# A change to a kernel

A Trainium2 kernel in raw Bass. Each change is traced through the code before it is run; then its result is given, and at the end why.

## The inputs

From the reference program:

~~~python
D_MODEL = 1024
BATCH = 1
SEQ = 256
DEPTH = 2
GRID_W = 64
CTX_LEN = 256
EPS = 1e-6
ROPE_BASE = 10000.0
ATTN_BLOCK = 128
A_HEADS = 4
A_DK = 128
A_DV = 128
A_WIDTH = A_HEADS * A_DK
HGRN_CHUNK = 16
B_HEADS = 4
B_HALF = 64
B_DV = 2 * B_HALF
B_WIDTH = B_HEADS * B_DV
EVEN_IN = 5 * A_WIDTH + 3 * B_WIDTH
C_HEADS = 16
C_KV_HEADS = 4
C_HEAD_DIM = 64
C_WINDOW = 128
ODD_IN = (C_HEADS + 2 * C_KV_HEADS) * C_HEAD_DIM
N_EXPERTS = 16
N_GROUPS = 4
EXPERTS_PER_GROUP = N_EXPERTS // N_GROUPS
TOP_K = 2
D_EXPERT = 1024
MOE_BLOCK = 128
N_EVEN = (DEPTH + 1) // 2
N_ODD = DEPTH // 2
F32 = jnp.float32
DEPTH_2 = 1
F_GROUP_W = 128
F_WIDTH = D_MODEL // 2
F_GROUPS = F_WIDTH // F_GROUP_W
D_INNER = (3 * D_MODEL) // 2
SSD_HEAD_DIM = 64
SSD_HEADS = D_INNER // SSD_HEAD_DIM
SSD_GROUPS = 4
D_STATE = 128
CONV_W = 3
CHUNK = 128
CONV_CH = D_INNER + 2 * SSD_GROUPS * D_STATE
N_BRANCH = 2
P_IN = F_WIDTH + D_INNER + CONV_CH + 2 * SSD_HEADS + N_BRANCH * D_MODEL
EC_FACTOR = 2
def setup_inputs(seed=0):
    out = dict(first_inputs(seed))
    for name, value in second_inputs(seed + 1).items():
        if name != "x":
            out[name + "_2"] = value
    return out
def setup_inputs(seed=0):
    import zlib
    import numpy as np
    out = dict(_drawn_inputs(seed))
    spreads = {}
    factors = {'hgrn_lb_logits': 3.872,
     'hgrn_onorm_g': 3.215,
     'swa_sink': 8.0,
     'norm_ffn_post_2': 4.029,
     'd_skip_2': 2.953}
    for name, (base, spread) in spreads.items():
        noise = np.random.default_rng([zlib.crc32(name.encode()), seed]).standard_normal(out[name].shape)
        drawn = base * np.exp(spread * noise) if base else spread * noise
        out[name] = __import__('jax').numpy.asarray(drawn.astype(out[name].dtype))
    for name, factor in factors.items():
        out[name] = (out[name] * factor).astype(out[name].dtype)
    return out
~~~

## The kernel

This version passes the check below. Parts that the changes do not touch are left out, as marked.

~~~python
import math
import numpy as np
import concourse.bass as bass
from concourse import mybir
P = 128
D = 1024
NS = 5
SLOT = 8 * 512
F32 = mybir.dt.float32
U32 = mybir.dt.uint32
I32 = mybir.dt.int32
F32R = mybir.dt.float32r
# ... lines 13 to 26 left out
def constants():
# ... lines 28 to 57 left out
    for n, b in enumerate((16, 8, 4, 2, 1)):
        for d, (even, odd) in enumerate(((near, t32), (t32, near))):
# ... lines 60 to 76 left out
        self.sem, self.base, self.step = sem, base, step
# ... lines 78 to 82 left out
    def new(self, name, by, step=1):
        idle = self.idle.setdefault(by, [])
        if idle:
            sem, base = idle.pop(0)
        else:
            self.made += 1
            sem, base = self.nc.alloc_semaphore(f"{name}_{self.made}"), 0
        sig = Sig(sem, base, step)
        sig.by = by
        return sig
    def retire(self, total, *sigs):
        for s in sigs:
            self.idle[s.by].append((s.sem, s.base + s.step * total))
class Steps:
    def __init__(self, eng, sem):
        self.eng, self.sem, self.n = eng, sem, 0
# ... lines 99 to 104 left out
    def settle(self, ins):
        self.add(ins)
        self.eng.wait_ge(self.sem, self.n)
class Pieces:
    def __init__(self):
        self.rows, self.at = [], {}
        self.slot, self.use, self.prev, self.order, self.count = [], [], [], [], {"pe": 0, "dve": 0}
    def add(self, key, src, by, k=8, width=512):
        self.at[key] = len(self.rows)
# ... lines 114 to 116 left out
    def place(self, slots, start, end, extra=(), once=(), first=0, going=None):
        uses = {}
        for s in self.slot:
            uses[s] = uses.get(s, 0) + 1
        free = [(s, None) for s in slots]
        going = start if going is None else going
        for n in range(start, end):
            if n == first:
                free += [(s, None) for s in extra]
            if not free:
                while self.slot[going] in once:
                    going += 1
                free.append((self.slot[going], going))
                going += 1
            s, before = free.pop(0)
            self.slot.append(s)
            self.prev.append(before)
            self.use.append(uses.get(s, 0))
            uses[s] = uses.get(s, 0) + 1
def program(nc, I, out):
    pe, dve, act, pool, sp = nc.tensor, nc.vector, nc.scalar, nc.gpsimd, nc.sync
    S = Signals(nc)
    vs = Steps(dve, nc.alloc_semaphore("vector_step"))
# ... lines 140 to 152 left out
    def tile(name, words, at, dt=F32, parts=P):
        placed[0] += 1
        return nc.alloc_sbuf_tensor_at(f"{name}_{placed[0]}", [parts, words], dt, offset=low + 4 * at)[:, :]
# ... lines 156 to 162 left out
    X = fixed("X", 4 * D).rearrange("p (c d) -> p c d", c=4)
    MOD = fixed("MOD", D, parts=12)
# ... lines 165 to 171 left out
    SQ = fixed("SQ", D, mybir.dt.bfloat16, room=D // 2)
# ... lines 173 to 178 left out
    def bank(i, n=1):
        return PS[:, i * 512:(i + n) * 512]
    def room(name, words, at, dt=F32, parts=P):
        assert at + words <= ROOM, (name, at + words)
        return tile(name, words, A0 + at, dt, parts)
    def chunked(a, c):
        return a.rearrange("p (c n) -> p c n", c=c)
# ... lines 186 to 193 left out
    XP = nc.dram_tensor("XP", [XROWS, D], F32).ap()
    YP = nc.dram_tensor("YP", [XROWS, D], F32).ap()
    M0 = nc.dram_tensor("M0", [12, D], F32).ap()
    M1 = nc.dram_tensor("M1", [12, D], F32).ap()
    M2 = nc.dram_tensor("M2", [12, D], F32).ap()
    HD = nc.dram_tensor("HD", [P, 8 * 512], F32).ap()
    def mm(o, l, r, start, stop, **kw):
        return pe.matmul(o, l, r, start=start, stop=stop, **kw)
    W = Pieces()
# ... lines 203 to 220 left out
    def add_half_rows(key, w):
        for h in range(2):
            W.add(key + (h,), cols(w, 0, k0=512 * h, k=4, width=D), "dve", k=4, width=D)
# ... lines 224 to 236 left out
    for e in range(16):
        for m, h in PAIRS:
            W.add((1, e, m, h), cols(moe[m][1, e], 0, k0=512 * h, k=4, width=D), "pe", k=4, width=D)
# ... lines 240 to 256 left out
    moe2 = len(W.rows)
    last_experts = {"g": I["w_e_gate_2"], "u": I["w_e_up_2"], "d": I["w_e_down_2"]}
    for g in range(4):
        for m in "gud":
            for e0 in (4 * g, 4 * g + 2):
                for h in range(2):
                    for e in (e0, e0 + 1):
                        W.add((2, e, m, h), cols(last_experts[m][0, e], 0, k0=512 * h, k=4, width=D), "pe", k=4, width=D)
    end2 = len(W.rows)
# ... lines 266 to 272 stand in the diff
    cut_low = S.new("cut_low", "dve")
    unit_done = S.new("unit_done", "pe")
    wide_slots = {}
    def piece(key):
        n = W.at[key]
        s, (_, _, k, width) = W.slot[n], W.rows[n]
        a = ring_t[:, s * SLOT:(s + 1) * SLOT] if s < NS else wide_slots[s]
        return chunked(a[:, 0:k * width], k), n
    def piece_unit(key, q):
        n = W.at[key]
# ... lines 283 to 290 left out
    def add_units(pairs):
        for key, q in pairs:
            last_unit[W.at[key]] = len(units)
# ... lines 294 to 307 left out
    def sync_pieces(start, end):
        for n in range(start, end):
            src, by, k, width = W.rows[n]
            before = W.prev[n]
            if before is not None and W.rows[before][1] == "pe":
                sp.wait_ge(*consumed(before))
            elif before is not None:
                sp.wait_ge(*cut_low(last_unit[before]))
            dst, _ = piece(next_key[n])
            sp.dma_start(dst, src).then_inc(landed(n)[0], 16)
    next_key = {n: key for key, n in W.at.items()}
    class Cut:
        def __init__(self, first, n, bufs, source=None, sigs=None):
            self.first, self.n, self.bufs = first, n, bufs
            self.source = source
            self.high, self.low, self.done = sigs or (cut_high, cut_low, unit_done)
        def weights(self, i):
            if self.source:
                return self.source(i)
            return piece_unit(*units[self.first + i])
        def through(self, i):
            return self.done(self.first + i)
        def scalar(self, i):
# ... lines 331 to 334 left out
            if i >= len(self.bufs):
                act.wait_ge(*self.done(self.first + i - len(self.bufs)))
            act.copy(self.bufs[i % len(self.bufs)][0], w).then_inc(self.high.sem, 1)
        def vector(self, i):
# ... lines 339 to 342 left out
            dve.wait_ge(*self.high(self.first + i))
            dve.tensor_tensor(low, w, high.bitcast(F32), ALU.subtract).then_inc(self.low.sem, 1)
        def tensor_T(self, i, outs, parts, q):
            h, l = (two(a) for a in self.bufs[i % len(self.bufs)])
            xh, xl = parts
            pe.wait_ge(*self.low(self.first + i))
            for j, o in enumerate(outs):
                sl = slice(j * P, (j + 1) * P)
                for c in range(2):
                    k = 2 * q + c
                    mm(o, h[:, c, sl], xh[:, k, :], k == 0, False)
                    mm(o, h[:, c, sl], xl[:, k, :], False, False)
                    last = mm(o, l[:, c, sl], xh[:, k, :], False, k == 7)
            last.then_inc(self.done.sem, 1)
        def tensor(self, i, outs, parts, q, first, last):
            h, l = (two(a) for a in self.bufs[i % len(self.bufs)])
            pe.wait_ge(*self.low(self.first + i))
            for o, (th, tl) in zip(outs, parts):
                for c in range(2):
                    s_, e_ = first and c == 0, last and c == 1
# ... lines 363 to 366 left out
        def tensor_row(self, i, outs, parts, k):
            h, l = (two(a) for a in self.bufs[i % len(self.bufs)])
            xh, xl = (a[:, k, :] for a in parts)
            pe.wait_ge(*self.low(self.first + i))
            for j, o in enumerate(outs):
                mm(o, xh, h[:, j, :], k == 0, False)
                mm(o, xh, l[:, j, :], False, False)
            for j, o in enumerate(outs):
# ... lines 375 to 380 left out
    def normed(chunks, shift, scale, U, HT, rs, squares, there=(), mod_there=()):
# ... lines 382 to 396 left out
        class stage:
            def scalar():
                if squares is not None:
                    for s in there:
                        act.wait_ge(*s)
                    for i, c in enumerate(chunks):
                        if i:
                            act.wait_ge(*squared(i - 1))
                        act.activation(squares, X[:, c, :], ACT.Square, accum_out=rs[:, i:i + 1]).then_inc(squared.sem, 1)
# ... lines 406 to 408 left out
                for i in range(1, n, 2):
                    act.mul(U[:, chunks[i], :], X[:, chunks[i], :], rs[:, i:i + 1]).then_inc(odd_made.sem, 1)
# ... lines 411 to 416 left out
            def vector_mean():
# ... lines 418 to 422 left out
                dve.tensor_scalar(rs[:, 0:n], rs[:, 0:n], 1.0 / D, EPS, ALU.mult, ALU.add).then_inc(meant.sem, 1)
# ... lines 424 to 426 left out
            def vector_rows():
# ... lines 428 to 430 left out
                for i in range(0, n, 2):
                    dve.tensor_scalar(U[:, chunks[i], :], X[:, chunks[i], :], rs[:, i:i + 1], None, ALU.mult).then_inc(even_made.sem, 1)
# ... lines 433 to 480 left out
    def to_all(src, n):
        return to_row(src).to_broadcast([P, n])
    h4 = lambda a: a.rearrange("p (h t) -> p h t", h=4)
    allc = (0, 1, 2, 3)
    mod_place = [room("mod_place", 1536, at) for at in (9984, 14336, 12032, 12032, 12032, 12032, 19456, 19456)]
# ... lines 486 to 495 left out
    for u, m in enumerate(MODS):
# ... lines 497 to 502 left out
    def mod_tiles(u):
        place = mod_place[u]
        return place[:, 0:512], place[0:12, 512:1024], place[0:6, 1024:1536]
    def mod_banks(u):
        return (bank(6), bank(7)) if u < 6 else (bank(7), bank(7))
    def mod_gpsimd(u):
        _, _, bias, gains, _, _, h = MODS[u]
        _, GB, br = mod_tiles(u)
        sl = slice(512 * h, 512 * h + 512)
# ... lines 512 to 518 left out
        pool.dma_start(br, bias.rearrange("(a b) -> a b", b=D)[:, sl]).then_inc(loaded.sem, 16)
        for row, g in gains:
            for r in range(2):
                pool.dma_start(GB[row + r:row + r + 1, :], to_row(g)[:, sl]).then_inc(loaded.sem, 16)
# ... lines 523 to 547 left out
    def mod_vector(u):
# ... lines 549 to 552 left out
        dve.wait_ge(*consumed(W.at[tag, js[-1], h]))
# ... lines 554 to 582 left out
    def front_sync():
# ... lines 584 to 587 left out
        sp.dma_start(X[:, 0:2, :], I["x"][0].rearrange("(c p) d -> p c d", p=P)).then_inc(x_in.sem, 16)
        sp.dma_start(X[:, 2:4, :], I["ctx"][0].rearrange("(c p) d -> p c d", p=P)).then_inc(x_in.sem, 16)
# ... lines 590 to 622 left out
    H = chunked(room("H", 4 * D, 0), 4)
# ... lines 624 to 661 left out
    def part_scalar(HT, HP, q):
        sl = slice(2 * q, 2 * q + 2)
        act.copy(HP[0][:, sl, :], HT[:, sl, :]).then_inc(part_high.sem, 1)
    def part_vector(HT, HP, q):
        sl = slice(2 * q, 2 * q + 2)
        dve.wait_ge(*part_high(q))
        dve.tensor_tensor(HP[1][:, sl, :], HT[:, sl, :], HP[0][:, sl, :].bitcast(F32), ALU.subtract).then_inc(part_low.sem, 1)
# ... lines 669 to 694 left out
    def project_a_vector():
# ... lines 696 to 721 left out
        for n in range(3):
# ... lines 723 to 726 left out
            if n == 0:
                vs.settle(dve.tensor_tensor(t8, lg[:, 0:8], lg[:, 8:16], ALU.max))
                vs.settle(dve.tensor_tensor(t8, t8, lg[:, 16:24], ALU.max))
                dve.tensor_tensor(l3, l3, t8.unsqueeze(1).to_broadcast([P, 3, 8]), ALU.subtract).then_inc(lb_taken.sem, 1)
# ... lines 731 to 800 left out
    def hgrn_vector(d):
# ... lines 802 to 804 left out
        end = 127 if d == 0 else 0
        qs, ks = halves(d)
        for step, c in enumerate(chunk_order(d)):
# ... lines 808 to 811 left out
            for i in range(10):
                if i < 7:
# ... lines 814 to 819 left out
                    dve.tensor_tensor(n2(es[l % 2]), n2(cum), r_, ALU.subtract).then_inc(R["diff"].sem, 1)
# ... lines 821 to 862 left out
            dve.tensor_tensor(h4(ee), h4(cum)[:, :, end:end + 1].to_broadcast([P, 4, P]), h4(cum),
                              ALU.subtract).then_inc(R["left"].sem, 1)
# ... lines 865 to 878 left out
    def hgrn_scalar(d):
        _, _, ee, kk, qq, A_, tA, Sf = hgrn_tiles[d]
        et, R = ets[d], recur[d]
        end = 127 if d == 0 else 0
# ... lines 883 to 894 left out
        for step, c in enumerate(chunk_order(d)):
# ... lines 896 to 915 left out
            for i in range(4):
                sl = slice(32 * i, 32 * i + 32)
# ... lines 918 to 926 left out
            act.copy(tA, hgrn_bank(d, 10 * step + 8)).then_inc(R["t_taken"].sem, 1)
            yield
    def hgrn_tensor(d):
# ... lines 930 to 932 left out
        for step, c in enumerate(chunk_order(d)):
# ... lines 934 to 937 left out
            for i in range(10):
                if 1 <= i < 9:
# ... lines 940 to 958 left out
                    else:
                        for h in range(4):
                            for j in range(4):
                                sl = slice(32 * j, 32 * j + 32)
# ... lines 963 to 989 left out
    def mods(one, us, turns=1):
# ... lines 991 to 1022 left out
    def onorm_scalar():
        act.dma_start(HT.rearrange("p c t -> p (c t)"), HD).then_inc(ht_in.sem, 16)
        act.dma_start(X[:, 0:2, :], I["x"][0].rearrange("(c p) d -> p c d", p=P)).then_inc(x_back.sem, 16)
        act.dma_start(X[:, 2:4, :], I["ctx"][0].rearrange("(c p) d -> p c d", p=P)).then_inc(x_back.sem, 16)
# ... lines 1027 to 1030 left out
    def onorm_vector():
# ... lines 1032 to 1042 left out
        for c in allc:
            for h in range(4):
                sl = slice(h * P, (h + 1) * P)
# ... lines 1046 to 1076 left out
    def project_b_gpsimd():
# ... lines 1078 to 1082 left out
        for dst, n in [(XP, n) for n in range(NZ)] + [(YP, n) for n in range(16, NZ)]:
            pool.dma_start(dst[n * P:(n + 1) * P, :].rearrange("p (a b) -> p a b", a=4),
                           zeros.unsqueeze(1).to_broadcast([P, 4, 256])).then_inc(xp_zero.sem, 16)
    def project_b_scalar():
        for q in range(4):
            act.copy(HP2[0][:, 2 * q:2 * q + 2, :], HT[:, 2 * q:2 * q + 2, :]).then_inc(part_high.sem, 1)
# ... lines 1089 to 1105 left out
    def project_b_vector():
# ... lines 1107 to 1117 left out
        for n in range(4):
            for q in range(4):
                cutB.vector(4 * n + q + 2)
            if n == 0:
# ... lines 1122 to 1129 left out
                dve.tensor_reduce(l2, two(lt), AX.X, ALU.add).then_inc(lam_summed.sem, 1)
# ... lines 1131 to 1146 left out
    def part_vector2(q):
        sl = slice(2 * q, 2 * q + 2)
        dve.wait_ge(*part_high(q))
        dve.tensor_tensor(HP2[1][:, sl, :], HT[:, sl, :], HP2[0][:, sl, :].bitcast(F32), ALU.subtract).then_inc(part_low.sem, 1)
# ... lines 1151 to 1190 left out
    even_taken, odd_taken, y_taken = S.new("even_taken", "dve"), S.new("odd_taken", "act"), S.new("y_taken", "dve")
# ... lines 1192 to 1202 left out
    def diff_tensor():
# ... lines 1204 to 1212 left out
        def turn(u):
# ... lines 1214 to 1216 left out
            if u > 1:
                pe.wait_ge(*(even_taken, odd_taken)[u % 2](u // 2 - 1))
# ... lines 1219 to 1221 left out
        def values(u):
            qi, h = divmod(u, 4)
            k0, nk = keys_of(qi)
            pe.wait_ge(*(even_taken, odd_taken)[u % 2](u // 2))
# ... lines 1226 to 1232 left out
    def diff_scalar():
# ... lines 1234 to 1240 left out
        def take(u):
            nk = keys_of(u // 4)[1]
            if u % 2:
# ... lines 1244 to 1246 left out
                act.copy(aT[1][:, 0:nk], bank(5)[:, 0:nk]).then_inc(odd_taken.sem, 1)
# ... lines 1248 to 1251 left out
    def diff_vector():
# ... lines 1253 to 1267 left out
        def take(u):
            nk = keys_of(u // 4)[1]
            if u % 2 == 0:
# ... lines 1271 to 1273 left out
                dve.tensor_copy(aT[0][:, 0:nk], bank(4)[:, 0:nk]).then_inc(even_taken.sem, 1)
        def keep(u):
            if u % 4 == 3:
                dve.wait_ge(*valued(u))
                first = inv[:, 2 * u - 6:2 * u + 2].rearrange("p (h m) -> p h m", m=2)[:, :, 0:1]
# ... lines 1279 to 1293 left out
        for c in allc:
            for h in range(4):
                sl = slice(h * P, (h + 1) * P)
# ... lines 1297 to 1333 left out
    def wo_scalar():
        for t in range(8):
            c, j = t // 2, 4 * (t % 2)
            act.wait_ge(*y_turned(t))
            act.copy(YP_[0][:, j:j + 4, c * P:(c + 1) * P], chunked(bank(t), 4)).then_inc(y_high.sem, 1)
        for i in range(8):
            cutW.scalar(i)
        for c in allc:
# ... lines 1342 to 1344 left out
            act.activation(SQ, X[:, c, :], ACT.Square, accum_out=XS[:, c:c + 1]).then_inc(x_squared.sem, 1)
    def wo_vector():
        for t in range(8):
            c, j = t // 2, 4 * (t % 2)
            sl = slice(c * P, (c + 1) * P)
            dve.wait_ge(*y_high(t))
            dve.tensor_tensor(YP_[1][:, j:j + 4, sl], chunked(bank(t), 4), YP_[0][:, j:j + 4, sl].bitcast(F32),
                              ALU.subtract).then_inc(y_low.sem, 1)
# ... lines 1353 to 1357 left out
        for h in range(2):
            for q in range(4):
                cutW.vector(4 * h + q + 2)
            sl = slice(h * 512, h * 512 + 512)
# ... lines 1362 to 1364 left out
            for c in allc:
# ... lines 1366 to 1368 left out
                dve.tensor_tensor(branch[c % 2], bank(k), gate_rows[c // 2][:, sl], ALU.mult).then_inc(added.sem, 1)
                dve.wait_ge(*added(k))
                dve.tensor_tensor(X[:, c, sl], X[:, c, sl], branch[c % 2], ALU.add).then_inc(gained.sem, 1)
# ... lines 1372 to 1382 left out
    def routed(layer, chunks, BL, zeroed, resume):
# ... lines 1384 to 1387 left out
        H = chunked(room("H", nch * D, 0), nch)
# ... lines 1389 to 1404 left out
        chance, row_turned, row_made = S.new("chances", "act"), S.new("row_turned", "pe"), S.new("row_made", "act")
        chosen, placed_ = S.new("chosen", "dve"), S.new("placed", "dve")
        sent = S.new("sent", "pool_q", 16)
        norm = normed(chunks, 6, 8, H, HT, XS, None)
        def route_gpsimd():
# ... lines 1410 to 1414 left out
            pool.wait_ge(*placed_(0))
            pool.wait_ge(*row_made(2 * nch - 1))
            if zeroed:
                pool.wait_ge(*zeroed)
            for i, c in enumerate(chunks):
                for k in range(2):
                    pool.indirect_dma_start(
                        out=XP[:, :], out_offset=bass.IndirectOffsetOnAxis(ap=DST[:, k * nch + i:k * nch + i + 1], axis=0),
                        in_=H[:, c, :], in_offset=None).then_inc(sent.sem, 16)
            pool.wait_ge(*sent(2 * nch - 1))
        def route_tensor():
# ... lines 1426 to 1432 left out
            for t in range(2 * nch):
# ... lines 1434 to 1436 left out
                if t > 5:
                    pe.wait_ge(*row_made(t - 6))
                for j in range(4):
                    last = pe.transpose(bank(2 + t % 6)[:, j * P:(j + 1) * P], HT[:, 4 * g + j, c * P:(c + 1) * P], ident)
                last.then_inc(row_turned.sem, 1)
# ... lines 1442 to 1454 left out
        def route_scalar():
            def rows(ts):
                for t in ts:
                    c, g = divmod(t, 2)
                    act.wait_ge(*row_turned(t))
                    act.copy(H[:, c, 512 * g:512 * g + 512], bank(2 + t % 6)).then_inc(row_made.sem, 1)
# ... lines 1461 to 1470 left out
        def route_vector():
# ... lines 1472 to 1525 left out
            dve.tensor_copy(DST[:, 0:2 * nch], rowf).then_inc(placed_.sem, 1)
# ... lines 1527 to 1638 left out
        def wide_product(B, m, mt, ks=range(8)):
            first = 2 * "gud".index(mt)
# ... lines 1641 to 1659 left out
        def wide_hidden(B, m):
            dve.wait_ge(*B.cut.through(B.first_unit(m, "u") + 7))
            for h in range(2):
                sl = slice(h * 512, h * 512 + 512)
# ... lines 1664 to 1772 left out
        def narrow_in_scalar(B, m):
            act.wait_ge(*B.x_turned(m))
            act.copy(xeT[m % 2], chunked(bank(4), 8)).then_inc(B.x_taken.sem, 1)
# ... lines 1776 to 1935 left out
        def combine_gpsimd():
# ... lines 1937 to 1943 left out
            if layer:
                pool.dma_start(fg, to_all(I["final_norm_g"], D)).then_inc(fg_in.sem, 16)
# ... lines 1946 to 1954 left out
        def combine_scalar():
# ... lines 1956 to 1959 left out
            for i, c in enumerate(chunks):
# ... lines 1961 to 1963 left out
                act.activation(SQ, X[:, c, :], ACT.Square, accum_out=XS[:, c:c + 1]).then_inc(x_squared.sem, 1)
        def combine_vector():
            for i, c in enumerate(chunks):
# ... lines 1967 to 1971 left out
                dve.tensor_tensor(X[:, c, :], X[:, c, :], a, ALU.add).then_inc(gained.sem, 1)
# ... lines 1973 to 1986 left out
    H = chunked(room("H", 4 * D, 4096), 4)
# ... lines 1988 to 2015 left out
    def qkv_tensor():
# ... lines 2017 to 2021 left out
        def double(g):
# ... lines 2023 to 2025 left out
            sl = slice(64 * (g % 2), 64 * (g % 2) + 64)
            mm(double_bank(g), twice[sl, :, :].rearrange("p a b -> p (a b)"), KR[sl, g // 2, :], True, True).then_inc(doubled.sem, 1)
# ... lines 2028 to 2049 left out
    def qkv_scalar():
        for u in range(14):
# ... lines 2052 to 2054 left out
            else:
                act.copy(qkv_dst(u), bank(u % 4)[:, 0:512 if u < 10 else 256]).then_inc(raw.sem, 1)
    def qkv_vector():
        dve.tensor_tensor(twice, ident[:, 0:64].unsqueeze(1).to_broadcast([P, 2, 64]),
                          ident[:, 64:P].unsqueeze(1).to_broadcast([P, 2, 64]), ALU.add).then_inc(twice_made.sem, 1)
# ... lines 2060 to 2086 left out
    even_taken, odd_taken, y_taken = S.new("even_taken", "dve"), S.new("odd_taken", "act"), S.new("y_taken", "act")
# ... lines 2088 to 2093 left out
    def window_tensor():
# ... lines 2095 to 2110 left out
        def values(p):
            qi, h, g, us = pair_of(p)
            if p % 2:
                pe.wait_ge(*odd_taken(3 * g + 2))
                pe.wait_ge(*even_taken(g))
# ... lines 2116 to 2123 left out
    def window_scalar():
# ... lines 2125 to 2133 left out
        def take(p):
            qi, h, g, us = pair_of(p)
            for i, u in enumerate(us):
                if u % 4 < 3:
# ... lines 2138 to 2140 left out
                    act.copy(aT[g % 2][:, u % 4 * 512:u % 4 * 512 + 512], bank(4 + i)).then_inc(odd_taken.sem, 1)
        def keep(p):
            qi, h, g, us = pair_of(p)
            if p % 2:
                act.wait_ge(*valued(g))
                act.copy(YT1[:, h // 2 - 1:h // 2 + 1, qi * P:(qi + 1) * P], two(value_bank(g))).then_inc(y_taken.sem, 1)
        return staggered_turns(16, exps, None, take, keep)
    def window_vector():
# ... lines 2149 to 2168 left out
        def take(p):
            qi, h, g, us = pair_of(p)
            if p % 2:
# ... lines 2172 to 2174 left out
                dve.tensor_copy(aT[g % 2][:, 1536:2048], bank(5)).then_inc(even_taken.sem, 1)
# ... lines 2176 to 2192 left out
    xc = (0, 1)
# ... lines 2194 to 2209 left out
    def owo_scalar():
        ready_table(ACT.Sqrt)
        for c in xc:
# ... lines 2213 to 2215 left out
            act.activation(SQ, X[:, c, :], ACT.Square, accum_out=XS[:, c:c + 1]).then_inc(x_squared.sem, 1)
    def owo_vector():
# ... lines 2218 to 2220 left out
        for h in range(2):
            sl = slice(h * 512, h * 512 + 512)
            for c in xc:
                k = 2 * h + c
                dve.wait_ge(*(consumed(W.at["owo", h]) if c else projected(h)))
                if k > 1:
                    dve.wait_ge(*gained(k - 2))
                dve.tensor_tensor(branch[c], bank(4 * (1 - h) + c), gate_row[:, sl], ALU.mult).then_inc(added.sem, 1)
                dve.wait_ge(*added(k))
                dve.tensor_tensor(X[:, c, sl], X[:, c, sl], branch[c], ALU.add).then_inc(gained.sem, 1)
# ... lines 2231 to 2240 left out
    def second_inputs_gpsimd():
        after_meeting(pool, met[pe].n)
        pool.dma_start(X[:, 2:4, :], I["ctx_2"][0].rearrange("(c p) d -> p c d", p=P)).then_inc(x2_in.sem, 16)
# ... lines 2244 to 2259 left out
    def last_norm_vector():
        dve.tensor_scalar(XS[:, 0:2], XS[:, 0:2], 1.0 / D, EPS, ALU.mult, ALU.add).then_inc(last_scaled.sem, 1)
# ... lines 2262 to 2267 left out
    def last_norm_scalar():
# ... lines 2269 to 2271 left out
        for i, c in enumerate((2, 3, 0, 1)):
# ... lines 2273 to 2276 left out
            act.activation(SQ, X[:, c, :], ACT.Square, accum_out=rs2[:, c:c + 1]).then_inc(x2_squared.sem, 1)
# ... lines 2278 to 2283 left out
    H = chunked(room("H", 4 * D, 4096), 4)
# ... lines 2285 to 2306 left out
    even_taken, odd_taken = S.new("even_taken", "dve"), S.new("odd_taken", "act")
# ... lines 2308 to 2320 left out
    def conv_tensor():
# ... lines 2322 to 2342 left out
        def turn(i):
            ch = chunk_at(i)
            if ch < 16:
                pe.wait_ge(*conv_silu(i))
                if ch > 1:
                    pe.wait_ge(*(even_taken, odd_taken)[ch % 2](ch // 2 - 1))
# ... lines 2349 to 2369 left out
    def conv_scalar():
# ... lines 2371 to 2385 left out
        def take(i):
            ch = chunk_at(i)
            if ch < 16 and ch % 2:
                act.wait_ge(*conv_turned(ch))
                act.copy(turn_dst(ch), chunked(bank(5), 4)).then_inc(odd_taken.sem, 1)
# ... lines 2391 to 2408 left out
    def conv_vector():
# ... lines 2410 to 2427 left out
        def take(i):
            ch = chunk_at(i)
            if ch < 16 and ch % 2 == 0:
                dve.wait_ge(*conv_turned(ch))
                dve.tensor_copy(turn_dst(ch), chunked(bank(4), 4)).then_inc(even_taken.sem, 1)
        def sums(ch):
            if ch == 0:
                dve.wait_ge(*sums_made(0))
                vs.settle(dve.tensor_copy(AC, bank(6)[:, 0:192]))
                dve.tensor_tensor(WS, bank(6)[:, 192:384], AC, ALU.subtract).then_inc(sums_taken.sem, 1)
# ... lines 2438 to 2446 left out
        dve.wait_ge(*consumed(W.at["dt", 0]))
# ... lines 2448 to 2455 left out
        dve.tensor_tensor(v4(DA), v4(DT), alog.unsqueeze(1).to_broadcast([P, 4, 48]), ALU.mult).then_inc(dt_made.sem, 1)
# ... lines 2457 to 2481 left out
    into = [k for k, op in enumerate(STATES) if op[0] == "to"]
# ... lines 2483 to 2485 left out
        for k, (way, d, c, first) in enumerate(STATES):
# ... lines 2487 to 2523 left out
        for k, (way, d, c, first) in list(enumerate(STATES))[2:]:
# ... lines 2525 to 2592 left out
    def within_scalar(c):
        for u in range(12):
# ... lines 2595 to 2598 left out
            for hh in range(2):
                for d in range(2):
                    col = c * 48 + d * 24 + 2 * u + hh
                    sl = slice((hh * 2 + d) * P, (hh * 2 + d + 1) * P)
# ... lines 2603 to 2692 left out
    def four_there(h, c):
        return consumed(W.at["four", h]) if c else four_made(h)
# ... lines 2695 to 2699 left out
    def mix_tensor():
# ... lines 2701 to 2787 left out
        for h in range(2):
            last = mm(bank(h), ident[0:12, 4:5].to_broadcast([12, P]), MOD[:, h * 512:h * 512 + 512], True, True)
        last.then_inc(gate_spread.sem, 1)
    def mix_scalar():
# ... lines 2792 to 2794 left out
        def high_y(ts):
            for t in ts:
                act.wait_ge(*y_turned(t))
                act.copy(y_dst(t, 0), chunked(bank(t), 4)).then_inc(y_high.sem, 1)
        def high_merged(g):
            for t in (2 * g, 2 * g + 1):
                act.wait_ge(*m_turned(t))
                act.copy(m_dst(t, 0), chunked(m_bank(t), 4)).then_inc(m_high.sem, 1)
# ... lines 2803 to 2821 left out
        act.copy(UF[:, 1, :], bank(7)).then_inc(uf_taken[1].sem, 1)
        high_y(range(3, 6))
        cuts((18,))
        for g in (1, 3):
            act.wait_ge(*v_made(g))
            act.copy(V1[:, g, :], v_bank(g)).then_inc(v_taken[1].sem, 1)
        cuts(range(19, 25))
        act.wait_ge(*cutM.through(21))
        act.copy(SB[:, 1, 0:512], bank(3)).then_inc(s_taken[1].sem, 1)
        for g in (1, 3):
            act.wait_ge(*ft_made(g))
            act.copy(FT[:, g, :], v_bank(g)[:, 0:256]).then_inc(ft_taken[1].sem, 1)
        cuts(range(25, 28))
        act.wait_ge(*cutM.through(27))
        act.copy(SB[:, 1, 512:1024], bank(5)).then_inc(s_taken[1].sem, 1)
        cuts(range(28, 31))
        for h in range(2):
            act.wait_ge(*four_there(h, 1))
            act.copy(FBR[:, 1, 512 * h:512 * h + 512], four_bank(h, 1)).then_inc(four_taken[1].sem, 1)
# ... lines 2841 to 2854 left out
        for h in range(2):
            act.wait_ge(*cutM.through(47 + 4 * h))
            act.copy(SB[:, 1, h * 512:h * 512 + 512], bank(OUT_BANKS[h] + 1)).then_inc(out_taken[1].sem, 1)
# ... lines 2858 to 2864 left out
        for c in xc:
# ... lines 2866 to 2868 left out
            act.activation(SQ, X[:, c, :], ACT.Square, accum_out=XS[:, c:c + 1]).then_inc(x_squared.sem, 1)
    def mix_vector():
# ... lines 2871 to 2873 left out
        def low_y(ts):
            for t in ts:
                dve.wait_ge(*y_high(t))
                dve.tensor_tensor(y_dst(t, 1), chunked(bank(t), 4), y_dst(t, 0).bitcast(F32), ALU.subtract).then_inc(y_low.sem, 1)
        def low_merged(g):
            for t in (2 * g, 2 * g + 1):
                dve.wait_ge(*m_high(t))
                dve.tensor_tensor(m_dst(t, 1), chunked(m_bank(t), 4), m_dst(t, 0).bitcast(F32), ALU.subtract).then_inc(m_low.sem, 1)
# ... lines 2882 to 2924 left out
        for j, n in enumerate(GATES):
# ... lines 2926 to 2928 left out
            sl = slice(n % 2 * 512, n % 2 * 512 + 512)
            for c in xc:
                k = 2 * j + c
                src = (FBR, SB)[n // 2][:, c, sl]
# ... lines 2933 to 2935 left out
                else:
                    vs.settle(dve.tensor_tensor(src, src, gt2[c], ALU.mult))
                    dve.wait_ge(*gate_used(k - 2))
                    dve.tensor_tensor(FBR[:, c, sl], FBR[:, c, sl], src, ALU.add).then_inc(gate_used.sem, 1)
# ... lines 2940 to 2946 left out
        dve.tensor_scalar(rs[:, 0:2], rs[:, 0:2], 1.0 / D, EPS, ALU.mult, ALU.add).then_inc(out_scaled.sem, 1)
# ... lines 2948 to 2950 left out
        for c in xc:
            vs.settle(dve.scalar_tensor_tensor(out=SB[:, c, :], in0=SB[:, c, :], scalar=rs[:, c:c + 1], in1=bank(0, 2),
                                               op0=ALU.mult, op1=ALU.mult))
            dve.tensor_tensor(X[:, c, :], X[:, c, :], SB[:, c, :], ALU.add).then_inc(gained.sem, 1)
# ... lines 2955 to 2960 left out
    S.retire(6, z_silu, z_used, y_turned, y_high, y_low)
    S.retire(1, y_scaled, y_rooted, gate_spread, out_scaled, out_rooted, *uf_taken)
    S.retire(2, y_squared, y_normed, *v_taken, *ft_taken, *s_taken, *four_taken, *out_taken, four_made, out_squared, gained, x_squared)
    S.retire(4, v_made, ft_made, m_turned, m_high, m_low)
    S.retire(8, gate_sig, gate_used)
    small_top[0] = 0
    rs, rw = small(8), small(256)
    af, rm, pt = small(32), small(2), small(32)
    XE = chunked(room("XE", 8 * 512, 0), 8)
# ... lines 2970 to 2980 stand in the diff
    hidT = [chunked(room("hidT", D, 13312 + D * i), 8) for i in range(2)]
# ... lines 2982 to 2991 stand in the diff
    after_mix = met[pe].n
    norm3 = normed(xc, 6, 8, H, HT2, XS, None)
    def choice_gpsimd():
        after_meeting(pool, after_mix)
        pool.memset(rw, 0.0).then_inc(rw_set.sem, 1)
# ... lines 2997 to 3004 stand in the diff
            pe.wait_ge(*s)
        for k in range(8):
            q = k % 4
            last = mm(bank(0)[32 * q:32 * q + 32, 0:256], chunked(rw, 8)[:, k, :], HT2[:, k, :], k < 4, k > 3, skip_group_check=True)
        last.then_inc(parts_made.sem, 1)
        for t in range(4):
            c, g = divmod(t, 2)
            if t == 2:
                pe.wait_ge(*parts_kept(0))
# ... lines 3014 to 3020 stand in the diff
        pe.wait_ge(*af_made(0))
        for c in xc:
            last = pe.transpose(bank(5)[0:16, c * P:(c + 1) * P], af[:, c * 16:c * 16 + 16], ident)
        last.then_inc(af_turned.sem, 1)
        pe.wait_ge(*placed_(0))
        for c in xc:
            last = pe.transpose(bank(6)[:, c * 16:c * 16 + 16], m16[0:16, 256 + c * P:256 + (c + 1) * P], ident[0:16, 0:16])
# ... lines 3028 to 3039 stand in the diff
    def choice_scalar():
        ready_table(ACT.Exp)
        act.wait_ge(*shifted(0))
        act.activation(af, af, ACT.Exp).then_inc(af_exped.sem, 1)
# ... lines 3044 to 3052 stand in the diff
    def choice_vector():
        for s in norm3.ready:
            dve.wait_ge(*s)
        dve.wait_ge(*parts_made(0))
        dve.tensor_copy(parts, bank(0)[:, 0:256]).then_inc(parts_kept.sem, 1)
        dve.wait_ge(*logits(0))
        vs.settle(dve.tensor_copy(af, bank(4)[:, 0:32]))
        vs.settle(dve.tensor_reduce(rm, a3, AX.X, ALU.max))
        dve.tensor_tensor(a3, a3, rm.unsqueeze(2).to_broadcast([P, 2, 16]), ALU.subtract).then_inc(shifted.sem, 1)
        dve.wait_ge(*af_exped(0))
        vs.settle(dve.tensor_reduce(rm, a3, AX.X, ALU.add))
        vs.settle(dve.reciprocal(rm, rm))
        dve.tensor_tensor(a3, a3, rm.unsqueeze(2).to_broadcast([P, 2, 16]), ALU.mult).then_inc(af_made.sem, 1)
        dve.wait_ge(*af_turned(0))
        wk_, pz, mv = m16[0:16, 0:256], m16[0:16, 256:512], m16[0:16, 512:520]
        vs.settle(dve.tensor_copy(wk_, bank(5)[0:16, 0:256]))
        for r in range(4):
            vs.settle(dve.max(mv, wk_))
            vs.settle(dve.match_replace(wk_, mv, wk_, -1.0))
        vs.settle(dve.tensor_scalar(wk_, wk_, 0.0, None, ALU.is_lt))
        vs.settle(dve.tensor_tensor_scan(pz[:, 0:P], ones[0:16, :], wk_[:, 0:P], 0.0, ALU.mult, ALU.add))
        vs.settle(dve.tensor_tensor_scan(pz[:, P:256], ones[0:16, :], wk_[:, P:256], pz[:, P - 1:P], ALU.mult, ALU.add))
        vs.settle(dve.tensor_tensor(pz, pz, wk_, ALU.mult))
        dve.tensor_scalar(pz, pz, 1.0, None, ALU.subtract).then_inc(placed_.sem, 1)
# ... lines 3077 to 3089 stand in the diff
    choice_gpsimd()
    choice_sync()
    norm3.tensor()
    norm3.scalar()
    norm3.vector()
    choice_tensor()
    choice_scalar()
    choice_vector()
# ... lines 3098 to 3106 stand in the diff
    gate_spread, gate_taken = S.new("gate_spread", "pe"), S.new("gate_taken", "dve")
    f_squared, f_scaled, f_rooted = S.new("f_squared", "act"), S.new("f_scaled", "dve"), S.new("f_rooted", "act")
    finished, out_stored = S.new("finished", "dve"), S.new("out_stored", "act_q", 16)
    def experts_tensor():
        def pair(b, T, g, j, mt):
            for part in range(2):
                both = [piece((2, 4 * g + k, mt, part)) for k in (j, j + 1)]
                for _, n in both:
                    pe.wait_ge(*landed(n))
                for i in range(4):
                    c = 4 * part + i
                    for h in range(2):
                        for k, (w, _) in zip((j, j + 1), both):
                            first = 32 * k if mt == "d" else 32 * (4 * g + k)
                            last = mm(bank(b + h)[32 * k:32 * k + 32, :], T[:, c, first:first + 32],
# ... lines 3122 to 3124 left out
        for h in range(2):
            last = mm(bank(h), ident[0:12, 10:11].to_broadcast([12, P]), MOD[:, h * 512:h * 512 + 512], True, True)
# ... lines 3127 to 3152 left out
    def experts_scalar():
        for g in range(4):
            for h in range(2):
                act.wait_ge(*consumed(W.at[2, 4 * g + 3, "g", 1]))
                act.activation(hid[g % 2][:, h * 512:h * 512 + 512], bank(4 + h), ACT.Silu).then_inc(silu_.sem, 1)
            for h in range(2):
                act.wait_ge(*consumed(W.at[2, 4 * g + 3, "d", 1]))
                act.copy(YE[:, g, h * 512:h * 512 + 512], bank(4 + h)).then_inc(ye_taken.sem, 1)
# ... lines 3161 to 3168 left out
        for c in xc:
            act.wait_ge(*finished(c))
            act.dma_start(out[0, c * P:(c + 1) * P, :], X[:, c, :]).then_inc(out_stored.sem, 16)
        act.wait_ge(*out_stored(1))
    def experts_vector():
        dve.wait_ge(*gate_spread(0))
        dve.tensor_copy(gate_row, bank(0, 2)).then_inc(gate_taken.sem, 1)
        for g in range(4):
            i = g % 2
            for h in range(2):
                t, sl = 2 * g + h, slice(h * 512, h * 512 + 512)
                dve.wait_ge(*consumed(W.at[2, 4 * g + 3, "u", 1]))
                dve.wait_ge(*silu_(t))
                dve.tensor_tensor(hid[i][:, sl], hid[i][:, sl], bank(6 + h), ALU.mult).then_inc(hidden.sem, 1)
# ... lines 3183 to 3186 left out
        dve.tensor_scalar(rs[:, 0:2], rs[:, 0:2], 1.0 / D, EPS, ALU.mult, ALU.add).then_inc(f_scaled.sem, 1)
# ... lines 3188 to 3190 left out
        for c in xc:
            vs.settle(dve.scalar_tensor_tensor(out=F2[:, c, :], in0=bank(2 * c, 2), scalar=rs[:, c:c + 1], in1=gate_row,
                                               op0=ALU.mult, op1=ALU.mult))
            dve.tensor_tensor(X[:, c, :], X[:, c, :], F2[:, c, :], ALU.add).then_inc(finished.sem, 1)
# ... lines 3195 to 3207 left out
    arrays, ins = {}, {}
# ... lines 3209 to 3211 left out
        ins[name] = nc.dram_tensor(f"in_{name}", a.shape, F32, kind="ExternalInput").ap()
# ... lines 3213 to 3216 left out
~~~

## The check

Each version is built for the chip and then run in the instruction-level simulator with its race detector on. The run must end, and the outputs must be finite and agree with the reference within bounds. A version can fail by a data race, a semaphore race, a deadlock, NaN or inf, wrong values, a read of memory that it has not written, or a refusal by the build. The simulator fills memory that was never written with NaN and refuses most reads of bytes that still belong to an earlier tile. The race detector takes semaphore waits and drains, with what follows from them, as order. Queue order serves between TensorE's matmuls and transposes, except in the row-tile case below; on another engine it does not order a compute instruction's write after an earlier compute instruction's read, whatever the distance. It also counts as data races, when nothing orders them, two engines on one PSUM bank and 32-partition quadrant, reads included; two matmuls from different row tiles of one tiling mode into one bank and quadrant; and two Pool instructions in which different Q7 cores both read or both write the same 16 partitions, the cores being counted from each operand's start partition. A wait on an engine's compute instruction covers its earlier compute instructions. Most reads of SBUF or PSUM bytes last written under another tensor's name are refused, padding included.

## Change 1, to the kernel above

~~~diff
--- before.py
+++ after.py
@@ -266,7 +266,7 @@
     W.place(range(NS), 0, end0)
     W.place(range(NS), end0, end1, extra=(5, 6, 7, 10), first=moe1 + NS)
     W.place(range(3), end1, moe2)
-    W.place((3, 4, 8, 11, 9), moe2, end2, once=(9,), going=moe2 - 3)
+    W.place((), moe2, end2, extra=(3, 4, 8, 11, 9), once=(9,), first=moe2 + 3, going=moe2 - 3)
     landed_sems = [nc.alloc_semaphore(f"piece_landed_{n}") for n in range(12)]
     used = S.new("piece_used", "pe")
     cut_high = S.new("cut_high", "act")
@@ -2970,11 +2970,11 @@
     SWT = chunked(room("SWT", 1024, 4096), 4)
     YEf = room("YE", 4 * D, 5120)
     YE = chunked(YEf, 4)
-    H = X[:, 2:4, :]
-    HT2 = chunked(room("HT2", 8 * 256, 13312), 8)
+    H, HT2 = chunked(room("H", 2 * D, 13312), 2), chunked(X[:, 2:4, :].rearrange("p c d -> p (c d)"), 8)
+    HH, HL = chunked(room("H_high", 2 * D, 13312, F32R), 2), [room("H_low", D, at, F32R) for at in (16640, 4096)]
     parts = room("logit_parts", 256, 15360)
-    SS = room("SS", 1024, 15616).rearrange("p (c e s) -> p c e s", c=2, e=16)
-    SW = room("SW", 1024, 16640).rearrange("p (c e s) -> p c e s", c=2, e=16)
+    SS = room("SS", 1024, 15616, F32R).rearrange("p (c e s) -> p c e s", c=2, e=16)
+    SW = X[:, 2, :].rearrange("p (c e s) -> p c e s", c=2, e=16)
     m16 = room("m16", 528, 17664)
     wide_slots[8], wide_slots[9], wide_slots[11] = room("ring", SLOT, ROOM - SLOT), YEf, room("ring", SLOT, 9216)
     hid = [X[:, 2 + i, :] for i in range(2)]
@@ -2982,10 +2982,12 @@
     F2, gate_row = chunked(room("F2", 2 * D, 0), 2), room("gate_row", D, 15616)
     rw_in, rw_set = S.new("router_in", "pool_q", 16), S.new("router_set", "pool")
     parts_made, parts_kept = S.new("logit_parts", "pe"), S.new("logit_parts_kept", "dve")
-    row_turned, row_made = S.new("row_turned", "pe"), S.new("row_made", "act")
+    row_turned, row_made, row_low = S.new("row_turned", "pe"), S.new("row_made", "act"), S.new("row_low", "dve")
     logits, af_turned, pz_turned, xe_made, sw_turned = (S.new(n, "pe") for n in (
         "logits", "affinity_turned", "places_turned", "xe_made", "sw_turned"))
-    shifted, af_made, placed_, picked = (S.new(n, "dve") for n in ("shifted", "affinities", "places", "picked"))
+    shifted, af_made, placed_, picked, sw_made = (S.new(n, "dve") for n in (
+        "shifted", "affinities", "places", "picked", "sw_made"))
+    ROW_BANKS, XE_BANKS = (1, 2, 3, 7), (0, 4, 5, 6, 1, 2, 3, 7)
     af_exped = S.new("affinity_exped", "act")
     even_taken, odd_taken = S.new("even_taken", "dve"), S.new("odd_taken", "act")
     a3 = two(af)
@@ -2997,8 +2999,9 @@
         pool.wait_ge(*rw_set(0))
         pool.dma_start(chunked(rw, 8)[:, :, 0:16], I["w_router_2"][0].rearrange("(c p) e -> p c e", p=P)).then_inc(rw_in.sem, 16)
     def choice_sync():
+        sync_pieces(moe2, moe2 + 3)
         after_meeting(sp, after_mix)
-        sync_pieces(moe2, end2)
+        sync_pieces(moe2 + 3, end2)
     def choice_tensor():
         pe.wait_ge(*rw_in(0))
         for s in norm3.ready:
@@ -3014,7 +3017,7 @@
                 for i in xc:
                     last = mm(bank(4)[:, i * 16:i * 16 + 16], parts[:, i * P:(i + 1) * P], KC[:, C_SUM:C_SUM + 16], True, True)
                 last.then_inc(logits.sem, 1)
-            b = bank((1, 2, 3, 7)[t])
+            b = bank(ROW_BANKS[t])
             for j in range(4):
                 last = pe.transpose(b[:, j * P:(j + 1) * P], HT2[:, 4 * g + j, c * P:(c + 1) * P], ident)
             last.then_inc(row_turned.sem, 1)
@@ -3028,12 +3031,21 @@
         last.then_inc(pz_turned.sem, 1)
         pe.wait_ge(*picked(1))
         pe.wait_ge(*row_made(3))
-        for k in range(8):
+        def rows_of(part, k, first, last_):
             for c in xc:
-                last = mm(bank(k), H[:, c, k * P:(k + 1) * P], SS[:, c, :, :].rearrange("p e s -> p (e s)"), c == 0, c == 1)
-            last.then_inc(xe_made.sem, 1)
+                ins = mm(bank(k), part(c)[:, k * P:(k + 1) * P], SS[:, c, :, :].rearrange("p e s -> p (e s)"),
+                         first and c == 0, last_ and c == 1)
+            return ins
+        for k in XE_BANKS[:4]:
+            rows_of(lambda c: HH[:, c, :], k, True, False)
+        pe.wait_ge(*row_low(3))
+        for i, k in enumerate(XE_BANKS):
+            if i > 3:
+                rows_of(lambda c: HH[:, c, :], k, True, False)
+            rows_of(lambda c: HL[c], k, False, True).then_inc(xe_made.sem, 1)
+        pe.wait_ge(*sw_made(1))
         for c in xc:
-            pe.wait_ge(*(even_taken, odd_taken)[c](0))
+            pe.wait_ge(*even_taken(2 * c))
             for i in range(4):
                 last = pe.transpose(bank(c)[:, i * P:(i + 1) * P], SW[:, c, 4 * i:4 * i + 4, :].rearrange("p e s -> p (e s)"), ident)
             last.then_inc(sw_turned.sem, 1)
@@ -3044,9 +3056,10 @@
         for t in range(4):
             c, g = divmod(t, 2)
             act.wait_ge(*row_turned(t))
-            act.copy(H[:, c, 512 * g:512 * g + 512], bank((1, 2, 3, 7)[t])).then_inc(row_made.sem, 1)
-        for k in (1, 3, 5, 7):
-            act.wait_ge(*xe_made(k))
+            act.copy(HH[:, c, 512 * g:512 * g + 512], bank(ROW_BANKS[t])).then_inc(row_made.sem, 1)
+        for i in (1, 3, 5, 7):
+            k = XE_BANKS[i]
+            act.wait_ge(*xe_made(i))
             act.copy(XE[:, k, :], bank(k)).then_inc(odd_taken.sem, 1)
         act.wait_ge(*sw_turned(1))
         act.copy(SWT[:, :, P:2 * P], chunked(bank(1), 4)).then_inc(odd_taken.sem, 1)
@@ -3077,13 +3090,22 @@
         dve.wait_ge(*pz_turned(0))
         vs.settle(dve.tensor_copy(pt, bank(6)[:, 0:32]))
         for c in xc:
-            vs.settle(dve.tensor_tensor(
+            dve.tensor_tensor(
                 SS[:, c, :, :], KC[:, C_IOTA:C_IOTA + 32].unsqueeze(1).to_broadcast([P, 16, 32]),
-                pt[:, c * 16:c * 16 + 16].unsqueeze(2).to_broadcast([P, 16, 32]), ALU.is_equal))
-            dve.tensor_tensor(SW[:, c, :, :], SS[:, c, :, :], a3[:, c, :].unsqueeze(2).to_broadcast([P, 16, 32]),
-                              ALU.mult).then_inc(picked.sem, 1)
-        for k in (0, 2, 4, 6):
-            dve.wait_ge(*xe_made(k))
+                pt[:, c * 16:c * 16 + 16].unsqueeze(2).to_broadcast([P, 16, 32]), ALU.is_equal).then_inc(picked.sem, 1)
+        dve.wait_ge(*row_turned(3))
+        for t in range(4):
+            c, g = divmod(t, 2)
+            sl = slice(512 * g, 512 * g + 512)
+            dve.wait_ge(*row_made(t))
+            dve.tensor_tensor(HL[c][:, sl], bank(ROW_BANKS[t]), HH[:, c, sl].bitcast(F32), ALU.subtract).then_inc(row_low.sem, 1)
+        dve.wait_ge(*picked(1))
+        for c in xc:
+            dve.tensor_tensor(SW[:, c, :, :], SS[:, c, :, :].bitcast(F32), a3[:, c, :].unsqueeze(2).to_broadcast([P, 16, 32]),
+                              ALU.mult).then_inc(sw_made.sem, 1)
+        for i in (0, 2, 4, 6):
+            k = XE_BANKS[i]
+            dve.wait_ge(*xe_made(i))
             dve.tensor_copy(XE[:, k, :], bank(k)).then_inc(even_taken.sem, 1)
         dve.wait_ge(*sw_turned(0))
         dve.tensor_copy(SWT[:, :, 0:P], chunked(bank(0), 4)).then_inc(even_taken.sem, 1)
@@ -3098,9 +3120,9 @@
     for eng in (pe, act, dve):
         meet(eng)
     S.retire(1, parts_made, parts_kept, rw_set, logits, af_turned, pz_turned, shifted, af_made, placed_, af_exped)
-    S.retire(2, picked, sw_turned)
+    S.retire(2, picked, sw_made, sw_turned)
     S.retire(8, xe_made)
-    S.retire(4, row_turned, row_made)
+    S.retire(4, row_turned, row_made, row_low)
     S.retire(5, even_taken, odd_taken)
     silu_, hidden, h_turned, h_taken = S.new("silu", "act"), S.new("hidden", "dve"), S.new("h_turned", "pe"), S.new("h_taken", "dve")
     ye_taken, summed = S.new("ye_taken", "act"), S.new("tokens_summed", "pe")
~~~

### Trace

Step 1. The hunks in order.
- `W.place((), moe2, end2, extra=(3, 4, 8, 11, 9), ..., first=moe2 + 3, ...)` changes which ring slots the last experts' pieces take.
- `H` moves from X chunks 2 and 3 to room word 13312. `HT2` moves from 13312 to X chunks 2 and 3. `HH` (F32R) aliases 13312. `HL` is two tiles at 16640 and 4096. `SS` becomes F32R and `SW` moves to X chunk 2.
- New signals are `row_low` and `sw_made`. New bank tuples are `ROW_BANKS` and `XE_BANKS`.
- `choice_sync` issues three pieces before the meeting.
- `choice_tensor` gathers with a high and a low part in a new bank order and changes its waits before the `SW` transposes.
- `choice_scalar` and `choice_vector` follow the new order. DVE gains four subtractions and a delayed `SW`.
- The retire counts gain the two new signals.

Step 2. Slot placement by hand. At n = moe2, `free` is empty and n is not `first`, so slot[moe2-3], one of 0 to 2, is taken with prev moe2-3. The same happens for moe2+1 and moe2+2. At n = moe2+3 the extras join: pieces +3 to +7 take 3, 4, 8, 11, 9 with prev None. At +8, `going` is moe2, so prev is moe2. At +15, `going` has reached moe2+7, whose slot 9 is in `once`, so it is skipped and moe2+8 is taken. There are 96 pieces, and the cycle continues with seven slots. Slot 9 holds one piece, the last of g=0 "g". It shares bytes with `YE`, which ScalarE writes only after `consumed(W.at[2, 4 * g + 3, "d", 1])`. That is later in PE order, so the slot is free by then.

Step 3. Can the early DMAs overwrite live weights? Before each of the three, `sync_pieces` waits for `consumed(before)` or `cut_low(last_unit[before])`. A low part follows `dve.wait_ge(*self.high(...))`, so both the ScalarE and the DVE read of that slot are finished. The landed wait for the earlier use has also passed. The pieces with prev None, in slots 3, 4, 8, 11 and 9, still come after `after_meeting(sp, after_mix)`. Whether something other than pieces sits in slots 0 to 2 during the mix is in left-out lines; `W.place(range(3), end1, moe2)` keeps those three as piece slots.

Step 4. Space map in words: `XE` 0-4096, `SWT` and `HL[1]` 4096-5120, `YE` 5120-9216, slot 11 9216-13312, `H`/`HH` 13312-15360, `parts` 15360-15616, `SS` 15616-16640, `HL[0]` 16640-17664, `m16` 17664-18192. The only new overlaps are `H` with `HH` and `HL[1]` with `SWT`. `HT2` is 8 × 256 = 2048 words, exactly X chunks 2 and 3. `SW` is 2 × 16 × 32 = 1024 words, exactly chunk 2.

Step 5. Is `HH` written while `H` is still needed? `norm3` writes and transposes `H` with chunk indices 0 and 1, which fit two chunks. ScalarE writes `HH` after `row_turned(t)`. Those transposes read `HT2`, after `norm3.ready`, so PE has finished reading `H`. The four copies cover c 0 and 1 and both 512 halves, all 2048 words, and PE reads `HH` after `row_made(3)`. Every byte read under the name `HH` was written under it.

Step 6. `SW` lies over `HT2[:, 0:4, :]`. PE reads `HT2` for the logits and the four row transposes. DVE runs `dve.wait_ge(*row_turned(3))` before any `sw_made` instruction, and that covers earlier PE work. All of these views carry the name X, as does `hid` later. The first writes of `H` and `HT2` compared with the mix's users of those places rest on the meeting behind `after_mix`, whose body is left out.

Step 7. Does ScalarE meet DVE in one row bank? For t = 0, ScalarE copies bank 1; DVE waits `row_made(0)` and then subtracts from bank 1 while ScalarE may be in bank 2. For t = 3 DVE waits `row_made(3)` before bank 7. DVE always follows in the same bank. The PSUM page counts even two reads in one bank and quadrant as a collision, so this wait is what matters, and it is present.

Step 8. PE's banks. Before the gather, DVE has read bank 0 (`parts`), bank 4 (`af`), bank 5 (`wk_`) and bank 6 (`pt`). All precede the `is_equal` instructions that raise `picked`, so `picked(1)` frees these four, exactly `XE_BANKS[:4]`. Banks 1, 2, 3 and 7 are entered only after `row_low(3)`, which follows both readers. These are the right groups.

Step 9. Accumulation. For k = 0: the high part at c=0 has start, c=1 has neither flag, the low part at c=0 has neither, and c=1 has stop. Banks 0, 4, 5 and 6 hold four open groups at once. The PSUM page says a first matmul clears bits only in its own bank, so another bank's group keeps its partial sum. For i = 4 (bank 1) all four matmuls run in succession. Each bank increments `xe_made` once, on its final matmul: 8 in all.

Step 10. Evacuation. ScalarE takes i = 1, 3, 5, 7, banks 4, 6, 2, 7. DVE takes i = 0, 2, 4, 6, banks 0, 5, 1, 3. Each `XE[:, k, :]` is filled once. Before transposing into bank 0, PE waits `even_taken(0)`, which is bank 0. Before bank 1 it waits `even_taken(2)`, the third even copy, i = 4, bank 1. The index is correct. Counts are 4 + 1 = 5 on both signals, matching `S.retire(5, ...)`; `row_low` has 4 and `sw_made` 2, which also match.

Step 11. Can the waits lock? DVE goes from `picked` through `row_low` and `sw_made` to `xe_made(0)`, needing only `row_turned` and `row_made` before that. PE reaches the first `xe_made` after `picked(1)`, `row_made(3)` and `row_low(3)`. ScalarE's row copies need only `row_turned`. No cycle appears.

Step 12. The removed `vs.settle` on `SS`: DVE then reads `SS` itself for `SW`. `dve.wait_ge(*picked(1))` precedes that read, which the VectorE page's warning on same-engine reads calls for. `pt` keeps its settle. `a3` was completed before `af_made`, and DVE later waited on `af_turned`, which depends on it.

Step 13. `HL[1]` under `SWT`: DVE writes `SWT` after `sw_turned(0)` and ScalarE after `sw_turned(1)`. Both PE increments follow the low matmuls and `row_low(3)`. Two halves of 128 columns in each 256-column chunk fill `SWT`, so later reads see its own name.

Step 14. Operands and values. Both matmul operands are F32R with 512 moving columns. The high part is written as F32R by `act.copy`, the low by a DVE subtraction with one PSUM and one SBUF input, as `part_scalar` and `part_vector` form theirs. `SS` holds only 0 and 1, so high plus low restores the rows closely. `SW` multiplies a bitcast of exact values and is transposed as F32 against `ident`.

Step 15. No fault was found. The riskiest new accesses are the DVE reads of the row banks beside ScalarE, closed by `dve.wait_ge(*row_made(t))`, and PE's re-entry into bank 1, closed by `even_taken(2 * c)`. What remains open is the unseen use of ring slots 0 to 2 and of word 13312 late in the mix. The forecast is that the version will pass.

Verdict before the run: it passes the check (chance of passing: 83 in 100).

### Result

The version passed the check. It also gave the right result on a Trainium2 chip.

## Why change 1 passed

A near version was refused by the build:

~~~text
AssertionError: matmul: lhsT has dtype dt.float32r and rhs dt.float32; when either input is float32 or float32r both must have the same dtype (the compiler back end fails NEFF generation with NCC_IBIR034 "Mixing of 32-bit and non-32-bit Matmult inputs not supported"); tensor_copy one operand into a tile of the other's dtype
  line 3236, in kernel: program(nc, ins, out)
  line 3114, in program: norm3.tensor()
  line 467, in tensor: stage.tensor_turn(range(nb))
  line 462, in tensor_turn: last = pe.transpose(bank(t)[:, 256 * j + c * P:256 * j + (c + 1) * P],
~~~

From that version to this one (the hunks that bear on the fault; 2 others are left out):

~~~diff
--- before.py
+++ after.py
@@ -2971,9 +2971,9 @@
     YEf = room("YE", 4 * D, 5120)
     YE = chunked(YEf, 4)
-    H, HL = X[:, 2:4, :].bitcast(F32R), chunked(room("H_low", 2 * D, 13312, F32R), 2)
-    HT2 = chunked(room("HT2", 8 * 256, 13312), 8)
+    H, HT2 = chunked(room("H", 2 * D, 13312), 2), chunked(X[:, 2:4, :].rearrange("p c d -> p (c d)"), 8)
+    HH, HL = chunked(room("H_high", 2 * D, 13312, F32R), 2), [room("H_low", D, at, F32R) for at in (16640, 4096)]
     parts = room("logit_parts", 256, 15360)
     SS = room("SS", 1024, 15616, F32R).rearrange("p (c e s) -> p c e s", c=2, e=16)
-    SW = room("SW", 1024, 16640).rearrange("p (c e s) -> p c e s", c=2, e=16)
+    SW = X[:, 2, :].rearrange("p (c e s) -> p c e s", c=2, e=16)
     m16 = room("m16", 528, 17664)
     wide_slots[8], wide_slots[9], wide_slots[11] = room("ring", SLOT, ROOM - SLOT), YEf, room("ring", SLOT, 9216)
@@ -3057,5 +3057,5 @@
             c, g = divmod(t, 2)
             act.wait_ge(*row_turned(t))
-            act.copy(H[:, c, 512 * g:512 * g + 512], bank(ROW_BANKS[t])).then_inc(row_made.sem, 1)
+            act.copy(HH[:, c, 512 * g:512 * g + 512], bank(ROW_BANKS[t])).then_inc(row_made.sem, 1)
         for i in (1, 3, 5, 7):
             k = XE_BANKS[i]
~~~

The likeliest break is one buffer serving two matmuls of different operand types. `norm3` scales rows into `H` and transposes them in `norm3.tensor()`; the gather later multiplies high parts by the F32R `SS`. The rule comes from the message, not a skill page: when either matmul input is float32 or float32r, both must have the same dtype.

The near version declared `H` as `X[:, 2:4, :].bitcast(F32R)`. Its build stopped inside `norm3.tensor()`, at a `pe.transpose` with lhsT float32r and rhs float32. The message names no tensors; the pair is likely `H` and the F32 identity, since that version's first hunk is what gives `H` the type F32R.

The passing version keeps `H` as `chunked(room("H", 2 * D, 13312), 2)`, F32 by default, and adds `HH`, an F32R tile at the same word. `act.copy(HH[:, c, 512 * g:512 * g + 512], bank(ROW_BANKS[t]))` writes all 2048 words of `HH` before PE reads them after `row_made(3)`. So the transposes see F32 on both sides and the gather sees F32R on both. `H` is dead by then: each copy waits for `row_turned(t)`, whose transposes read `HT2`, made from `H`.

The trace in hindsight. Step 5 carried most: it follows `H` into `HH` by bytes and names. Step 14 checked types for the gather and the `SW` transposes but not for `norm3`'s transposes of `H`, the place where the near version was refused.

Step 11 is false in "ScalarE's row copies need only `row_turned`": `act.wait_ge(*shifted(0))` and the Exp stand before them on that queue. No cycle follows, because PE issues the logits before the transposes of t = 2. Step 4 is false in "The only new overlaps": `SW` over `HT2` in X chunk 2, which step 6 treats, is new as well, and `hidT` at word 13312 now lies over `H` and `HH`. Step 14 likens the inputs of the low part to those of `part_vector`, which subtracts two SBUF operands; the printed match with one PSUM input is in `wo_vector`.

Steps 3, 6 and 15 left the meeting and the mix's late use of slots 0 to 2 and of word 13312 to unprinted lines. The pass settles these for the simulator; the chip run gave right values.

To carry over. When a buffer is retyped to float32r for one matmul, list every other matmul or transpose that reads it and check that both operands there still share one dtype; in a second tile over the same bytes, every byte that a matmul reads must be written under its own name before it is read.
